# A change to a kernel

A Trainium2 kernel in Tile. Each change is traced through the code before it is run; then its result is given, and at the end why.

## The inputs

From the reference program:

~~~python
D_MODEL = 1024
BATCH = 1
SEQ = 256
DEPTH = 1
N_MIXERS = 4
EPS = 1e-6
CONV_WIDTH = 31
HGRN_EXPAND = 128
HGRN_HEADS = D_MODEL // HGRN_EXPAND
HGRN_CHUNK = 64
POOL_WINDOWS = (2, 4, 8, 16)
POOL_GROUPS = len(POOL_WINDOWS)
POOL_DIM = D_MODEL // POOL_GROUPS
SB_HEADS = 16
SB_HEAD_DIM = D_MODEL // SB_HEADS
SB_BLOCK = 128
MOE_GROUPS = 4
MOE_EXPERTS_PER_GROUP = 8
MOE_EXPERTS = MOE_GROUPS * MOE_EXPERTS_PER_GROUP
MOE_TOP_K = 2
MOE_HIDDEN = D_MODEL // 2
MOE_BLOCK = 128
DEPTH_2 = 2
N_A = DEPTH_2 // 2
N_B = DEPTH_2 - N_A
H_A = 16
NOPE_A = 64
ROPE_A = 32
V_A = 64
Q_LORA = 768
KV_LORA = 256
WIDTH_A = H_A * V_A
QBLOCK = 128
H_B = 16
HD_B = 64
WIDTH_B = H_B * HD_B
MOBA_BLOCK = 256
MOBA_TOPK = 3
QCHUNK = 8
THETA = 10000.0
LN_EPS = 1e-5
RMS_EPS = 1e-6
ALPHA = (2 * DEPTH_2) ** 0.25
BETA = (8 * DEPTH_2) ** (-0.25)
_drawn_inputs = setup_inputs
def setup_inputs(seed=0):
    out = dict(first_inputs(seed))
    for name, value in second_inputs(seed + 1).items():
        if name != "x":
            out[name + "_2"] = value
    return out
def setup_inputs(seed=0):
    import zlib
    import numpy as np
    out = dict(_drawn_inputs(seed))
    spreads = {}
    factors = {'ada_b': 3.007,
     'norm_mix_g': 5.403,
     'conv_b_in': 8.0,
     'conv_b_dw': 7.356,
     'conv_ln_g': 4.909,
     'conv_ln_b': 6.692,
     'moe_b_rg': 8.0,
     'moe_b_re': 8.0,
     'mla_q_norm_2': 8.0,
     'mla_kv_norm_2': 8.0}
    for name, (base, spread) in spreads.items():
        noise = np.random.default_rng([zlib.crc32(name.encode()), seed]).standard_normal(out[name].shape)
        drawn = base * np.exp(spread * noise) if base else spread * noise
        out[name] = __import__('jax').numpy.asarray(drawn.astype(out[name].dtype))
    for name, factor in factors.items():
        out[name] = (out[name] * factor).astype(out[name].dtype)
    return out
~~~

## The kernel

This version passes the check below. Parts that the changes do not touch are left out, as marked.

~~~python
from contextlib import ExitStack
import concourse.bass as bass
import concourse.tile as tile
from concourse import mybir
F32 = mybir.dt.float32
F32R = mybir.dt.float32r
I32 = mybir.dt.int32
AF = mybir.ActivationFunctionType
OP = mybir.AluOpType
AX = mybir.AxisListType
P = 128
T = 256
NT = 2
D = 1024
KD = 8
E = 32
FH = 512
CAP = 64
TAPS = 31
PADL = 31
UW = PADL + T
VW = 284
EPS = 1e-6
NH = 16
QL = 768
KVL = 256
RD = 32
ALPHA = 4.0 ** 0.25
LN_EPS = 1e-5
BIG = 1.0e30
V_C, V_AB, V_MIX, V_FFN, V_BIN, V_BDW, V_LNG, V_LNB, V_QN, V_KN, V_FIN = 0, 8, 56, 64, 72, 88, 96, 104, 112, 118, 120
V_ROWS = 128
W_LG, W_LB = 0, 8
C_ID, C_SLOT, C_SEL, C_TRI, C_ID4, C_I32, C_N = 0, 128, 192, 320, 448, 480, 512
T_MASK, T_COSA, T_SINA, T_COSB, T_SINB, T_R32, T_R64, T_COSK, T_SINK, T_N = (
    0, 256, 512, 768, 1024, 1280, 1408, 1536, 1600, 1664)
CONV_PE = (4, 5, 6, 7)
VV_N = (1, 2)
VV_ACT = [(n, b) for n in VV_N for b in range(4)]
WSP = 4
LN_DVE = tuple(range(8))
HALVED = (3,)
ADA_AT = (2, 8, 8, 8)
CONV = ((0,), (4,), (1,), (5,), (6,), (2, 3), (7,))
PRE = 2
LAST_CUT = 4
RING_A = 3
RING_B = 3
RING_D_AT = 2
RING_D = 2
OVF_AT = 20
TC_ACT = (1,3,5,7)
SPLIT_AHEAD = 2
TC_FIRST = 3
TC_TAGS = ("pt", "pt", "sc2", "sc3")
KR_ACT = 1
KN_ACT = (1, 3)
ROT_Q = ("pj","sc3")
ROT_KV = ("pj", "sc0", "sc3", "sc1")
ROT_Q0 = ("pj", "pj")
ROT_OUT = ("pj", "pj", "sc0", "sc1")
ROT_B = ("pj", "pj", "sc0", "sc1")
QC_ACT = (0,1)
SPLIT_FIRST = 2
SPLIT_EARLY = 2
GATE_A = ()
GATE_B = (0, 1)
OUT_A = 4, 1
OUT_B = 4, 2
WARM = 3
SPLIT_WAIT = 2
FIN_ACT = ((0, 1), (1, 0))
CQ_FIRST = 2
def pieces():
    out = []
    def add(shape, *key):
        out.append((key, shape))
    def add_ada(v):
        for h in range(2):
            add((KD, 512), "ada", v * D + h * 512)
    add_ada(1)
    add_ada(0)
    for q in range(4):
        add((KD, 512), "cwi", 256 * q)
    for v in (4, 3, 2, 5):
        add_ada(v)
    wo_at = len(out)
    for h in range(2):
        add((KD, 512), "cwo", 512 * h)
    moe_from = len(out)
    def add_moe(e, part):
        add(((KD, FH), (KD, FH), (4, D))[part], "moe", e, part)
# ... lines 93 to 115 left out
PIECES, WO_AT, MOE_FROM, MOE_TO = pieces()
class Weights:
    def __init__(self, nc, pools, ahead):
        self.nc, self.pools, self.ahead = nc, pools, ahead
        self.src, self.tiles, self.nload, self.nget, self.cap = [], [], 0, 0, 1 << 30
        self.named, self.cuts = {}, {}
    def add(self, ap, shape, pool=None):
        if pool is None:
            pool = self.pools.pop(0)
            self.pools.append(pool)
        self.src.append((ap, shape, pool))
    def fill(self, upto):
        while self.nload < min(upto, self.cap, len(self.src)):
            ap, shape, pool = self.src[self.nload]
            n = 1
            for s in shape:
                n *= s
            t = self.named.get(pool, pool).tile([P, 4096], F32, name="w", tag="w")
            v = t[:, :n]
            if len(shape) == 2:
                v = v.rearrange("p (a b) -> p a b", a=shape[0])
            elif len(shape) == 3:
                v = v.rearrange("p (a b c) -> p a b c", a=shape[0], b=shape[1])
            h = n // self.cuts.get(self.nload, 1)
            for i in range(0, n, h):
                self.nc.sync.dma_start(t[:, i:i + h], ap[:, i:i + h])
            self.tiles.append(v)
            self.nload += 1
    def peek(self, n):
        self.fill(self.nget + n + 1)
        return self.tiles[self.nget + n]
    def get(self):
        i = self.nget
        self.fill(i + 1 + self.ahead)
        self.nget += 1
        t = self.tiles[i]
        self.tiles[i] = None
        return t
def build(tc, A, out, dbg=None, stop=None):
# ... lines 155 to 157 left out
    PSUM = bass.MemoryType.PSUM
    def dump(name, t):
        if name in dbg:
            nc.sync.dma_start(dbg[name], t)
    def mm(o, l, r, start, stop):
        ins = nc.tensor.matmul(o, l, r, start=start, stop=stop)
        if pe_order:
            tc.keep_in_program_order(ins)
        return ins
    def tr(o, i):
        ins = nc.tensor.transpose(o, i, ident)
        if pe_order:
            tc.keep_in_program_order(ins)
    pe_order = []
    const = ctx.enter_context(tc.tile_pool(name="const", bufs=1))
    ring_a = ctx.enter_context(tc.tile_pool(name="ring_a", bufs=RING_A))
    ctxR, ctxE = ExitStack(), ExitStack()
    ring_b = ctxR.enter_context(tc.tile_pool(name="ring_b", bufs=RING_B))
# ... lines 176 to 183 left out
    W = Weights(nc, order, 2 * (RING_A + RING_B))
# ... lines 185 to 204 left out
    rt = ctxR.enter_context(tc.tile_pool(name="rt", bufs=1))
    ctxH = ExitStack()
    hx = ctxH.enter_context(tc.tile_pool(name="hx", bufs=1, side="right"))
    pre = ctxB.enter_context(tc.tile_pool(name="pre", bufs=1))
    cst = const.tile([P, C_SEL], F32, name="cst")
    cstp = pre.tile([P, C_N - C_SEL], F32, name="cstp")
    vec = const.tile([P, V_ROWS], F32, name="vec")
    x2 = pre.tile([P, NT, D], F32, name="x2")
    vraw = pre.tile([P, P], F32, name="vraw")
    nc.sync.dma_start(vraw, A["vecs"])
    nc.sync.dma_start(cst, A["cst"][:, :C_SEL])
    nc.sync.dma_start(cstp, A["cst"][:, C_SEL:])
    W.fill(1)
    nc.sync.dma_start(x2, A["x"][0].rearrange("(t p) d -> p t d", p=P))
    ident = cst[:, C_ID:C_ID + P]
    slot64 = cst[:, C_SLOT:C_SLOT + CAP]
    sel, tri, id4, i32 = (cstp[:, c - C_SEL:c - C_SEL + n] for c, n in ((C_SEL, P), (C_TRI, P), (C_ID4, 32), (C_I32, 32)))
    ones = pre.tile([P, P], F32, name="ones")
    nc.vector.memset(ones, 1.0)
    mean1 = pre.tile([P, P], F32, name="mean1")
    nc.vector.memset(mean1, 1.0 / D)
    crep = pre.tile([P, KD, 32], F32, name="crep")
    modc = const.tile([P, 48], F32, name="modc")
    zeros = pre.tile([P, 74], F32, name="zeros")
    nc.vector.memset(zeros, 0.0)
    aff = const.tile([P, 4, KD], F32, name="aff")
    small = const.tile([P, 16], F32, name="small")
    expn = const.tile([P, 8], F32, name="expn")
    nc.gpsimd.memset(expn, -0.5)
    def rsqrt(dst, ss, scale, eps):
        n = dst.shape[-1]
        nc.vector.tensor_scalar(dst, ss, scale, eps, op0=OP.mult, op1=OP.add)
        return nc.gpsimd.tensor_tensor(out=dst, in0=dst, in1=expn[:, :n], op=OP.pow)
    def split(hi, lo, src, eng=None):
        a = nc.scalar.copy(hi, src)
        return a, (eng or nc.vector).tensor_sub(lo, src, hi.bitcast(F32))
    def scaled_split(hi, lo, src, g):
        a = nc.scalar.activation(hi, src, AF.Identity, scale=g)
        return a, nc.vector.scalar_tensor_tensor(lo, src, g, hi.bitcast(F32), op0=OP.mult, op1=OP.subtract)
    def ada_part(psp, pool, ps=None):
        w = W.get()
        pt = psp.tile([P, 512], F32, name="adp", tag="adp")
        for k in range(KD):
            j = k % 4
            mm(pt[32 * j:32 * j + 32, :], crep[:, k, :], w[:, k, :], k < 4, k >= 4)
        if ps is None:
            ps = pool.tile([P, 512], F32, name="ads", tag="ads")
        nc.scalar.copy(ps, pt)
        return ps
    def ada_cols(v, psp, pool):
        for h in range(2):
            ps = ada_part(psp, pool)
            pc = psp.tile([P, 4, 4, 32], F32, name="adc", tag="adc")
            for q in range(4):
                nc.tensor.transpose(pc[:, q].rearrange("p j r -> p (j r)"), ps[:, P * q:P * q + P], ident)
            c = slice(8 * v + 4 * h, 8 * v + 4 * h + 4)
            nc.vector.reduce_sum(modc[:, c], pc[:, :, :, 0], axis=AX.X)
            nc.vector.tensor_add(modc[:, c], modc[:, c], vec[:, V_AB + 8 * v + 4 * h:V_AB + 8 * v + 4 * h + 4])
    def ada_row(v, h, ps, psp):
        pr = psp.tile([P, 512], F32, name="adr", tag="adr")
        mm(pr, sel, ps, True, False)
        for q in range(4):
            r = V_AB + 8 * v + 4 * h + q
            mm(pr[:, P * q:P * q + P], ident[:, r:r + 1].to_broadcast([P, P]), vraw, False, q == 3)
        nc.scalar.copy(ps, pr)
    wk = ctxB.enter_context(tc.tile_pool(name="wk", bufs=2))
    ctxP = ExitStack()
    xy = ctxP.enter_context(tc.tile_pool(name="xy", bufs=1))
    ctxV = ExitStack()
    cv = ctxV.enter_context(tc.tile_pool(name="cv", bufs=1))
    ctxS = ExitStack()
    wsp = ctxS.enter_context(tc.tile_pool(name="wsp", bufs=WSP))
    psA = ctxB.enter_context(tc.tile_pool(name="psA", bufs=1, space=PSUM))
    psU = ctxB.enter_context(tc.tile_pool(name="psU", bufs=2, space=PSUM))
    wr = pre.tile([P, KD, 36], F32, name="wr")
    br = pre.tile([P, 36], F32, name="br")
    wdw = pre.tile([P, KD, TAPS], F32, name="wdw")
    wcol = pre.tile([P, 256], F32, name="wcol")
    pv = psU.tile([P, P], F32, name="pv", tag="tp")
# ... lines 284 to 286 left out
    nc.vector.tensor_mul(small[:, 0:8], small[:, 0:8], vec[:, V_C:V_C + 8])
    nc.vector.tensor_copy(crep, small[:, 0:8].unsqueeze(2).to_broadcast([P, KD, 32]))
    W.fill(5)
    nc.sync.dma_start(wdw, A["wdw"])
    W.fill(6)
    nc.sync.dma_start(wcol, A["wcol"])
    nc.sync.dma_start(wr.rearrange("p k n -> p (k n)"), A["wr"])
    nc.sync.dma_start(br, A["br"].to_broadcast([P, 36]))
    sq = xy.tile([P, D], F32, name="sq", tag="up")
    st = pre.tile([P, 8], F32, name="st")
# ... lines 297 to 299 left out
    xn = xy.tile([P, NT, D], F32, name="xn", tag="y")
    for t in range(NT):
        nc.vector.tensor_scalar(xn[:, t, :], x2[:, t, :], st[:, 2 + t:3 + t], None, op0=OP.mult)
    def transpose_k(src, k):
        pt = psU.tile([P, T], F32, name="pt", tag="tp")
        for t in range(NT):
            nc.tensor.transpose(pt[:, P * t:P * t + P], src[:, t, P * k:P * k + P], ident)
        return pt
    ada_cols(1, psA, wk)
    xT = xy.tile([P, KD, T], F32, name="xT", tag="up")
# ... lines 310 to 315 left out
    def halves(w, c0):
        ws = []
        for i in range(2):
            wh = wsp.tile([P, 4, P], F32R, name="wh", tag="wh")
            wl = wsp.tile([P, 4, P], F32R, name="wl", tag="wl")
            split(wh, wl, w[:, 4 * i:4 * i + 4, c0:c0 + P])
            ws.append((wh, wl))
        return ws
    first = halves(W.peek(2), 0)
    ada_cols(0, psA, wk)
    hh = hx.tile([P, KD, T], F32R, name="hh")
    hl = hx.tile([P, KD, T], F32R, name="hl")
# ... lines 328 to 332 left out
    y = xy.tile([P, KD, T], F32, name="y", tag="y")
    def uproj(w, c0, ws=None):
        ws = ws or halves(w, c0)
        pu = psU.tile([P, T], F32, name="pu", tag="pu")
        n = 0
        for k in range(KD):
            wh, wl = ws[k // 4]
            for l, r in ((wh, hh), (wh, hl), (wl, hh)):
                mm(pu, l[:, k % 4, :], r[:, k, :], n == 0, n == 23)
                n += 1
        return pu
    def conv_taps(ms):
        for k in range(TAPS):
            for m in ms:
                u = up[:, m, k + 1:k + 1 + T]
                if k == 0:
                    nc.vector.tensor_scalar(y[:, m, :], u, wdw[:, m, 0:1], vec[:, V_BDW + m:V_BDW + m + 1],
                                            op0=OP.mult, op1=OP.add)
                else:
                    nc.vector.scalar_tensor_tensor(y[:, m, :], u, wdw[:, m, k:k + 1], y[:, m, :],
                                                   op0=OP.mult, op1=OP.add)
    def conv_pe(m, n):
        py = psU.tile([P, T], F32, name="py", tag="pu") if n else psA.tile([P, T], F32, name="py", tag="adr")
        cvp = (cv, cv2)[n % 2]
        vs, ws = [], []
        for b in range(4):
            bb = 4 * m + b
            vv = cvp.tile([P, VW], F32, name="vv", tag=f"vv{b}")
            if (n, b) in VV_ACT:
                for j in range(4):
                    nc.scalar.copy(vv[32 * j:32 * j + 32, :], up[32 * b:32 * b + 32, m, 3 - j:3 - j + VW])
            else:
                pvv = psU.tile([P, VW], F32, name="pvv", tag="tp")
                for j in range(4):
                    mm(pvv[32 * j:32 * j + 32, :], ident[:, 32 * b:32 * b + 32], up[:, m, 3 - j:3 - j + VW], True, True)
                nc.scalar.copy(vv, pvv)
            vs.append(vv)
            wb = cvp.tile([P, 8, 32], F32, name="wb", tag=f"wb{b}")
            nc.gpsimd.tensor_tensor(out=wb, in0=id4.unsqueeze(1).to_broadcast([P, 8, 32]),
                                    in1=wcol[:, bb * 8:bb * 8 + 8].unsqueeze(2).to_broadcast([P, 8, 32]),
                                    op=OP.mult)
            ws.append(wb)
        for g in range(8):
            for b in range(4):
                mm(py[32 * b:32 * b + 32, :], ws[b][:, g, :], vs[b][:, 28 - 4 * g:28 - 4 * g + T], g == 0, g == 7)
        nc.scalar.activation(y[:, m, :], py, AF.Identity, bias=vec[:, V_BDW + m:V_BDW + m + 1])
    up = None
    for q in range(4):
        w = W.get()
        for i in range(2):
# ... lines 383 to 385 left out
            if up is None:
                up = xy.tile([P, KD, UW], F32, name="up", tag="up")
                nc.gpsimd.memset(up[:, :, 0:PADL], 0.0)
            sg = wk.tile([P, T], F32, name="sg", tag="sg")
# ... lines 390 to 396 left out
    cv2 = ctxV.enter_context(tc.tile_pool(name="cv2", bufs=1))
    ring_c = ctxE.enter_context(tc.tile_pool(name="ring_c", bufs=1, side="right"))
# ... lines 399 to 401 left out
    mp = wk.tile([P, T], F32, name="mp", tag="mp", bufs=1)
    CONV_ORDER = [k for g in CONV for k in g]
    asum = wk.tile([P, T], F32, name="asum", tag="asum", bufs=1)
    ssum = wk.tile([P, T], F32, name="ssum", tag="ssum", bufs=1)
    def running_sum(i, acc, new, first):
        if i == first + 1:
            nc.gpsimd.tensor_add(acc, y[:, CONV_ORDER[first], :], new)
        elif i > first:
            nc.gpsimd.tensor_add(acc, acc, new)
    def products(col, src, stop):
        for t in range(NT):
            mm(pst[:, col + t:col + t + 1], src[:, P * t:P * t + P], mean1[:, 0:1], False, stop and t == NT - 1)
    def chunk_stats(i, k):
        nc.vector.tensor_sub(y[:, k, :], y[:, k, :], mp)
        if i < 6:
            s2 = ssum if i == 0 else wk.tile([P, T], F32, name="s2", tag="sg")
# ... lines 418 to 426 left out
        elif i > 5:
            s2 = wk.tile([P, T], F32, name="s2", tag="sg")
# ... lines 429 to 432 left out
    g2b = rt.tile([P, D], F32, name="g2b")
    def ada_at(i):
        if i == ADA_AT[0]:
            ada_cols(4, psA, wk)
            nc.vector.scalar_tensor_tensor(aff[:, 1, :], modc[:, 32:40], 1.0, vec[:, V_FFN:V_FFN + 8],
                                           op0=OP.add, op1=OP.mult)
        if i == ADA_AT[1]:
            ada_cols(3, psA, wk)
            sw = pre.tile([P, KD, 36], F32, name="sw")
            s36 = pre.tile([P, 36], F32, name="s36")
            nc.vector.tensor_tensor(out=sw, in0=wr, in1=modc[:, 24:32].unsqueeze(2).to_broadcast([P, KD, 36]), op=OP.mult)
            nc.vector.reduce_sum(s36, sw.rearrange("p k n -> p n k"), axis=AX.X)
            pc36 = psA.tile([P, 36], F32, name="pc36", tag="adc")
            mm(pc36, ones, s36, True, True)
            nc.vector.tensor_add(br, br, pc36)
            nc.vector.tensor_tensor(out=wr, in0=wr, in1=aff[:, 1, :].unsqueeze(2).to_broadcast([P, KD, 36]), op=OP.mult)
        if i == ADA_AT[2]:
            ada_cols(2, psA, wk)
        if i == ADA_AT[3]:
            for h in range(2):
                ada_part(psA, wk, g2b[:, 512 * h:512 * h + 512])
    i = 0
    for group in CONV:
        if group[0] in CONV_PE:
            conv_pe(group[0], CONV_PE.index(group[0]))
        else:
            conv_taps(group)
        for k in group:
            if i < PRE:
                running_sum(i, asum, y[:, k, :], 0)
            if i == PRE - 1:
                pmp = psA.tile([P, T], F32, name="pmp", tag="pmu")
                mm(pmp, mean1, asum, True, True)
                nc.scalar.mul(mp, pmp, float(KD) / PRE)
                del pmp
                pms = psA.tile([P, T], F32, name="pms", tag="pmu")
                pst = psA.tile([P, 4], F32, name="pst", tag="adr")
                mm(pst, ones, zeros[:, 0:4], True, False)
                for j in range(PRE):
                    chunk_stats(j, CONV_ORDER[j])
# ... lines 473 to 479 left out
    wsp = ctxP.enter_context(tc.tile_pool(name="wsp", bufs=WSP))
# ... lines 481 to 484 left out
    nc.vector.tensor_mul(st[:, 2:4], st[:, 2:4], st[:, 2:4])
    nc.vector.scalar_tensor_tensor(st[:, 0:2], st[:, 0:2], EPS, st[:, 2:4], op0=OP.add, op1=OP.subtract)
    nc.gpsimd.tensor_tensor(out=st[:, 0:2], in0=st[:, 0:2], in1=expn[:, 0:2], op=OP.pow)
    rst = wk.tile([P, T], F32, name="rst", tag="mp", bufs=1)
    for t in range(NT):
        nc.vector.tensor_scalar(rst[:, P * t:P * t + P], ident, st[:, t:t + 1], None, op0=OP.mult)
    prs = psA.tile([P, T], F32, name="prs", tag="adr")
    mm(prs, ones, rst, True, True)
    for k in range(KD):
        nc.vector.tensor_sub(y[:, k, :], y[:, k, :], pms)
    yh = xy.tile([P, KD, T], F32R, name="yh", tag="up")
    xt = ctxP.enter_context(tc.tile_pool(name="xt", bufs=1))
    yl = xt.tile([P, KD, T], F32R, name="yl")
    for k in range(KD):
        nc.vector.tensor_mul(y[:, k, :], y[:, k, :], prs)
        ys = wk.tile([P, T], F32, name="ysl", tag="ht")
        nc.scalar.activation(ys, y[:, k, :], AF.Silu, scale=vec[:, V_LNG + k:V_LNG + k + 1],
                             bias=vec[:, V_LNB + k:V_LNB + k + 1])
        if k in LN_DVE:
            nc.vector.tensor_copy(yh[:, k, :], ys)
            nc.vector.tensor_sub(yl[:, k, :], ys, yh[:, k, :].bitcast(F32))
        else:
            split(yh[:, k, :], yl[:, k, :], ys)
    ada_at(KD)
    x2T = y
    pl = psA.tile([P, 74], F32, name="pl", tag="pmu")
    mm(pl, ones, zeros, True, False)
    def wout(ms, wss):
        parts = []
        for m, ws in zip(ms, wss):
            parts.append((ws, psU.tile([P, T], F32, name="po", tag="pu")))
        for k in range(KD):
            for ws, po in parts:
                wh, wl = ws[k // 4]
                mm(po, wh[:, k % 4, :], yh[:, k, :], k == 0, False)
                mm(po, wh[:, k % 4, :], yl[:, k, :], False, False)
                mm(po, wl[:, k % 4, :], yh[:, k, :], False, k == KD - 1)
        return [q[1] for q in parts]
    def before(m):
        nc.scalar.copy(x2T[:, m, :], transpose_k(x2, m))
    def residual(m, po):
        nc.vector.scalar_tensor_tensor(x2T[:, m, :], po, modc[:, 16 + m:17 + m], x2T[:, m, :], op0=OP.mult, op1=OP.add)
    def after(m):
        s2 = qsum if m == 0 else wk.tile([P, T], F32, name="s2", tag="sg")
        nc.scalar.activation(s2, x2T[:, m, :], AF.Square)
        if 0 < m < KD - 1:
            nc.gpsimd.tensor_add(qsum, qsum, s2)
        for t in range(NT):
            mm(pl[:, 36 * t:36 * t + 36], x2T[:, m, P * t:P * t + P], wr[:, m, :], False, False)
        if m >= KD - 2:
            for t in range(NT):
                mm(pl[:, 72 + t:73 + t], (qsum if m == KD - 2 else s2)[:, P * t:P * t + P], ones[:, 0:1], False,
                   m == KD - 1 and t == NT - 1)
        pt = psU.tile([P, NT, P], F32, name="pt", tag="tp")
        for t in range(NT):
            nc.tensor.transpose(pt[:, t, :], x2T[:, m, P * t:P * t + P], ident)
        nc.scalar.copy(x2[:, :, P * m:P * m + P], pt)
    qsum = wk.tile([P, T], F32, name="qsum", tag="ssum", bufs=1)
# ... lines 543 to 561 left out
    dump("x2", x2)
    del yh, yl, y, x2T
    ctxP.close()
    xs = ctxE.enter_context(tc.tile_pool(name="xs", bufs=1, side="right"))
    ring_d = ctxE.enter_context(tc.tile_pool(name="ring_d", bufs=RING_D, side="right"))
# ... lines 567 to 569 left out
    rsqrt(st[:, 6:8], pl[:, 72:74], 1.0 / D, EPS)
    nc.scalar.activation(expn[:, 4:5], st[:, 6:7], AF.Exp, scale=0.0)
    rs2 = rt.tile([P, NT], F32, name="rs2")
    nc.vector.tensor_copy(rs2, st[:, 6:8])
    xh2 = xs.tile([P, NT, D], F32R, name="xh2")
    xl2 = xs.tile([P, NT, D], F32R, name="xl2")
    for t in range(NT):
        nc.scalar.activation(xh2[:, t, :], x2[:, t, :], AF.Identity, scale=rs2[:, t:t + 1])
        nc.vector.scalar_tensor_tensor(xl2[:, t, :], x2[:, t, :], rs2[:, t:t + 1], xh2[:, t, :].bitcast(F32),
                                       op0=OP.mult, op1=OP.subtract)
    lg = pre.tile([P, NT, 36], F32, name="lg")
# ... lines 581 to 583 left out
    posp = rt.tile([P, NT, E], F32, name="posp")
    G = rt.tile([P, NT, E], F32, name="G")
    r1 = pre.tile([P, NT, 16], F32, name="r1")
# ... lines 587 to 589 left out
    g4 = pre.tile(B4, F32, name="g4")
    eq4 = pre.tile(B4, F32, name="eq4")
    em = pre.tile(B32, F32, name="em")
    t32 = pre.tile(B32, F32, name="t32")
    oh1 = pre.tile(B32, F32, name="oh1")
    oh2 = pre.tile(B32, F32, name="oh2")
    def first_max(val, n, mx, oh, tmp):
        b = [P, NT, n]
        nc.vector.reduce_max(mx, val, axis=AX.X)
        nc.vector.tensor_tensor(out=tmp, in0=val, in1=mx.to_broadcast(b), op=OP.is_lt)
        nc.vector.scalar_tensor_tensor(tmp, tmp, 64.0, i32[:, 0:n].unsqueeze(1).to_broadcast(b),
                                       op0=OP.mult, op1=OP.add)
        nc.vector.tensor_reduce(out=r1[:, :, 15:16], in_=tmp, op=OP.min, axis=AX.X)
        nc.vector.tensor_tensor(out=oh, in0=tmp, in1=r1[:, :, 15:16].to_broadcast(b), op=OP.is_equal)
# ... lines 604 to 619 left out
    nc.vector.tensor_mul(r1[:, :, 6:7], r1[:, :, 5:6], r1[:, :, 4:5])
    nc.vector.tensor_tensor(out=G, in0=oh1, in1=r1[:, :, 5:6].to_broadcast(B32), op=OP.mult)
    nc.vector.tensor_tensor(out=t32, in0=oh2, in1=r1[:, :, 6:7].to_broadcast(B32), op=OP.mult)
    nc.vector.tensor_add(G, G, t32)
    nc.vector.tensor_add(oh1, oh1, oh2)
    pp = psA.tile([P, NT, E], F32, name="pp", tag="adc")
    mm(pp[:, 0, :], tri, oh1[:, 0, :], True, True)
    mm(pp[:, 1, :], ones, oh1[:, 0, :], True, False)
    mm(pp[:, 1, :], tri, oh1[:, 1, :], False, True)
    nc.vector.scalar_tensor_tensor(posp, pp, 1.0, oh1, op0=OP.add, op1=OP.mult)
    for h in range(2):
        ada_row(5, h, g2b[:, 512 * h:512 * h + 512], psA)
# ... lines 632 to 634 left out
    ring_f = ctxE.enter_context(tc.tile_pool(name="ring_f", bufs=1, side="right"))
# ... lines 636 to 644 left out
    mo = ctxC.enter_context(tc.tile_pool(name="mo", bufs=1))
    pacc = ctxC.enter_context(tc.tile_pool(name="pacc", bufs=1, space=PSUM))
    pme = ctxC.enter_context(tc.tile_pool(name="pme", bufs=2, space=PSUM))
    acc = [[pacc.tile([P, 512], F32, name=f"acc{t}{j}") for j in range(2)] for t in range(NT)]
    def one_hots(n, pcol, slots, tag="oh"):
        oh = mo.tile([P, NT, n, CAP], F32R, name="oh", tag=tag)
        for t in range(NT):
            for i in range(n):
                nc.vector.tensor_scalar(oh[:, t, i], slots, pcol(i, t), None, op0=OP.is_equal)
        return oh
    def gather(oh, xg, ks, w, pg=None):
        if pg is None:
            pg = pme.tile([P, 512], F32, name="pg", tag="x")
# ... lines 658 to 672 left out
    ig = mo.tile([P, P + 4 * E], F32R, name="ig")
# ... lines 674 to 678 left out
    def scatter_matrix(oh, e):
        pt = pme.tile([P, NT, P + 2 * E], F32, name="pt2", tag="x")
# ... lines 681 to 684 left out
        se = mo.tile([P, 2, T], F32R, name="se")
        gs = mo.tile([P, 2], F32, name="gs", tag="gs", bufs=2)
# ... lines 687 to 695 left out
    def gated_scatter_matrix(pc, gc, slots):
        pt = pme.tile([P, T], F32, name="pt3", tag="x")
        for t in range(NT):
            go = mo.tile([P, 2, CAP], F32, name="go", tag="hid")
            for i in range(2):
                nc.vector.tensor_scalar(go[:, i], slots, pc[:, t:t + 1], gc[:, t:t + 1], op0=OP.is_equal, op1=OP.mult)
            tr(pt[:, P * t:P * t + P], go.rearrange("p e s -> p (e s)"))
            del go
        se = mo.tile([P, T], F32, name="sef", tag="se")
        nc.scalar.copy(se, pt)
        return se
    def proj_in(pgu, i, xs, w, k0=0, n=KD):
        for k in range(k0, k0 + n):
            for j in range(2):
                mm(pgu[64 * j:64 * j + 64, 256 * i:256 * i + 256], xs(k), w[:, k - k0, 256 * j:256 * j + 256],
                   k == 0, k == KD - 1)
    def hidden(pgu):
        hid = mo.tile([P, 256], F32, name="hid", tag="hid")
        nc.scalar.activation(hid, pgu[:, 0:256], AF.Silu)
        nc.vector.tensor_mul(hid, pgu[:, 256:512], hid)
        return hid
    def hidden_t(hid):
        pt = pme.tile([P, 256], F32, name="pth", tag="x")
        for q in range(2):
            tr(pt[:, P * q:P * q + P], hid[:, P * q:P * q + P])
        hT = mo.tile([P, 2, 2, CAP], F32, name="hTe", tag="hTe")
        nc.vector.tensor_copy(hT, pt.rearrange("p (q j s) -> p q j s", q=2, j=2))
        return hT
    def proj_out(hT, swap, w, between=None):
        pys = pme.tile([P, 512], F32, name="pys", tag="x")
        for c in range(4):
            j, q = c // 2, c % 2
            if c == 2 and between is not None:
                between()
            for i in range(2):
                o = 512 * (i ^ swap)
                mm(pys[64 * i:64 * i + 64, :], hT[:, q, j, :], w(c, o), c == 0, c == 3)
        return pys
    def overflow():
        with tc.For_i(0, E, 1) as e:
            pc = mo.tile([P, NT], F32, name="pc", tag="pc")
            gc = mo.tile([P, NT], F32, name="gc", tag="gc")
# ... lines 738 to 740 left out
            def part(n, k, c=0):
                wt = mo.tile([P, 512], F32, name="wo", tag="yh1")
                q = (D * k + c) if n == 2 else 512 * k
                nc.gpsimd.dma_start(wt, A["moe"][bass.ds(e, 1), n, :, q:q + 512].rearrange("o p n -> p (o n)"))
                return wt
            so = mo.tile([P, CAP], F32, name="so", tag="so")
            xg = mo.tile([P, KD, CAP], F32, name="xgo", tag="yl0")
            for r in range(1, T // CAP):
# ... lines 749 to 752 left out
                pgu = pme.tile([P, 512], F32, name="pgu", tag="x")
# ... lines 754 to 759 left out
                ys = mo.tile([P, 512], F32, name="yse", tag="yh0")
# ... lines 761 to 768 left out
    def scatter(item, t, first, last, js=(1, 0)):
        for j in js:
            for q in range(2):
                ins = mm(acc[t][j], item[0][:, j, P * t:P * t + P], item[1][j][q], first and q == 0, last and q == 1)
        return ins
    def start(e, xg, i, pgu, w, half=None):
        k0, n = (0, KD) if half is None else (KD // 2 * half, KD // 2)
        proj_in(pgu, i, lambda k: xg[:, k, CAP * (e % 4):CAP * (e % 4) + CAP], w[:, k0:k0 + n], k0, n)
    def group(e):
        return (one_hots(4, lambda i, t: posp[:, t, e + i:e + i + 1], slot64),
                mo.tile([P, KD, 4 * CAP], F32, name="xg", tag="xg"))
    def most_slots(mxi):
        mx = mo.tile([P, 2], F32, name="mx")
        nc.vector.reduce_max(mx[:, 0:1], posp.rearrange("p t e -> p (t e)"), axis=AX.X)
        pm = pme.tile([1, P], F32, name="pm", tag="x")
        nc.tensor.transpose(pm, mx[:, 0:1], ident)
        nc.vector.reduce_max(mx[0:1, 1:2], pm, axis=AX.X)
        nc.vector.tensor_copy(mxi, mx[0:1, 1:2])
    mxi = rt.tile([1, 1], I32, name="mxi")
# ... lines 788 to 792 left out
    def ahead():
        nonlocal hn
        hn = hidden_t(hid)
    def put():
        for t in range(NT):
            scatter(done, t, e < 4, False)
    for e in range(E):
        if e == OVF_AT:
            put()
        if e == OVF_AT:
# ... lines 803 to 806 left out
            rd = mo.tile([P, NT], F32, name="rd")
            nc.vector.reciprocal(rd, rs2)
            dg = mo.tile([P, 2, NT, P], F32R, name="dg", tag="yt")
# ... lines 810 to 816 left out
        if e == 0:
            pgu = pme.tile([P, 512], F32, name="pgu", tag="pgu")
# ... lines 819 to 824 left out
        if e + 1 < E:
            pgu = pme.tile([P, 512], F32, name="pgu", tag="pgu")
# ... lines 827 to 832 left out
        if e % 2 == 0:
# ... lines 834 to 842 left out
            y = [[mo.tile([P, 512], F32R, name=f"y{q}{j}", tag=f"y{q}{j}") for q in "hl"] for j in range(2)]
# ... lines 844 to 851 left out
        yt = mo.tile([P, 512], F32, name="yt", tag="yt")
# ... lines 853 to 865 left out
    xq = ctxD.enter_context(tc.tile_pool(name="xq", bufs=1, side="right"))
    x2 = xq.tile([P, NT, D], F32, name="x3")
    sp = ctxD.enter_context(tc.tile_pool(name="sp", bufs=4, side="right"))
    class Splits:
        def __init__(self):
            self.plan, self.ready, self.held, self.n = [], [], {}, 0
            self.after = ()
        def add(self, piece, view, shape):
            self.plan.append((piece, view, shape))
        def make(self):
# ... lines 876 to 888 left out
            h = sp.tile([P, 1024], F32R, name="sh", tag="sh")[:, :m].rearrange(pat, **kw)
            l = sp.tile([P, 1024], F32R, name="sl", tag="sl")[:, :m].rearrange(pat, **kw)
# ... lines 891 to 895 left out
        def get(self):
            while self.n < len(self.plan) and len(self.ready) <= SPLIT_AHEAD:
                self.make()
            return self.ready.pop(0)
    S = Splits()
    def plan_chunks(piece, cs, k=KD):
        for c in cs:
            S.add(piece, lambda w, c=c: w[:, :, P * c:P * c + P], (k, P))
    def plan_rows(piece, n):
        for k0 in range(0, KD, 2):
            S.add(piece, lambda w, k0=k0: w[:, k0:k0 + 2, :], (2, n))
    def plan_kv(c, s_):
        S.add("ukv", lambda w: w.rearrange("p k (h s d) -> p k h s d", s=2, d=64)[:, :, 8 * c:8 * c + 8, s_, :],
              (2, 8, 64))
    def plan_q(i):
        for c in (2, 0, 1):
            S.add(f"uq{i}", lambda w, c=c: (w.rearrange("p k (h d) -> p k h d", d=96)[:, :, :, 64:96] if c == 2 else
                                            w.rearrange("p k (h d) -> p k h d", d=96)[:, :, 2 * c:2 * c + 2, 0:64]),
                  (6, 4, 32) if c == 2 else (6, 2, 64))
# ... lines 915 to 943 left out
    pw = pme.tile([P, 512], F32, name="pw", tag="pgu")
# ... lines 945 to 948 left out
    junk = mo.tile([P, KD, 4 * CAP], F32, name="junk", tag="xg")[:, 0:2].rearrange("p a b -> p (a b)")
    sts = const.tile([P, 16], F32, name="sts")
# ... lines 951 to 964 left out
    S.after = (a, v)[:SPLIT_WAIT]
# ... lines 966 to 975 left out
    tl = ctxD.enter_context(tc.tile_pool(name="tl", bufs=1))
    t8 = ctxD.enter_context(tc.tile_pool(name="t8", bufs=7))
    tw = ctxD.enter_context(tc.tile_pool(name="tw", bufs=2))
    ps = ctxD.enter_context(tc.tile_pool(name="ps", bufs=1, space=PSUM))
    tbl = tl.tile([P, T_N], F32, name="tbl")
    nc.scalar.dma_start(tbl, A["tbl"])
    one1 = tl.tile([P, 1], F32, name="one1")
    nc.vector.memset(one1, 1.0)
    v2 = tl.tile([P, 32], F32, name="v2")
    v2r = tl.tile([32, P], F32, name="v2r")
    nc.scalar.dma_start(v2r, A["vecs2"])
    def tab(a, n=T):
        return tbl[:, a:a + n]
    def rows(*aps):
        t = big("rows", shape=(2, D))
        for i, ap in enumerate(aps):
            nc.scalar.dma_start(t[:, i, :], ap.to_broadcast([P, D]))
        return t
    def big(name, dt=F32, shape=(KD, T)):
        return t8.tile([P, *shape], dt, name=name, tag="t8")
    def to_channels(ts, src, g_col, b_col, hi, lo):
        c = slice(P * ts[0], P * ts[-1] + P)
        n = P * len(ts)
        for k in range(KD):
            tag = TC_TAGS[k % len(TC_TAGS)]
            pt = ps.tile([P, n], F32, name="pt", tag=tag, bufs=2 if tag == "pt" else 1)
# ... lines 1002 to 1007 left out
            xf = tw.tile([P, n], F32, name="xf", tag="xf")
# ... lines 1009 to 1017 left out
    def accumulator(n):
        tag = rotation.pop(0)
        rotation.append(tag)
        return ps.tile([P, n], F32, name="pj", tag=tag, bufs=2 if tag == "pj" else 1)
    def proj_t(wh, wl, kk, xh, xl):
        po = accumulator(T)
        for k in range(kk):
            mm(po, wh(k), xh[:, k, :], k == 0, False)
            mm(po, wh(k), xl[:, k, :], False, False)
            mm_last[:] = mm(po, wl(k), xh[:, k, :], False, k == kk - 1),
        return po
    mm_last = []
    def chunk_t(kk, xh, xl, pat=None):
        wh, wl = S.get()
        if pat is not None:
            wh, wl = wh.rearrange(pat), wl.rearrange(pat)
        return proj_t(lambda k: wh[:, k], lambda k: wl[:, k], kk, xh, xl)
# ... lines 1035 to 1038 left out
        def part(t, po, cols, k0, wh, wl):
            c = slice(P * t, P * t + P)
            for k in range(2):
                q = k0 + k
                mm(po, xh[:, q, c], wh[:, k, cols], q == 0, False)
                mm(po, xl[:, q, c], wh[:, k, cols], False, False)
                mm(po, xh[:, q, c], wl[:, k, cols], False, q == KD - 1)
# ... lines 1046 to 1050 left out
        ws = [S.get() for i in range(held)]
# ... lines 1052 to 1056 left out
    def rope_end():
        dst, raw, rh, rl, rot, cos, sin = ropes.pop(0)
        pr = ps.tile([P, T], F32, name="pr", tag="pt", bufs=2)
# ... lines 1060 to 1065 left out
        t1 = tw.tile([P, T], F32, name="t1", tag="xf")
# ... lines 1067 to 1072 left out
    def rope_flush():
        while ropes:
            rope_end()
    spare = [0, 1, 2]
    def rope_t(dst, pin, rot, cos, sin):
        raw = tw.tile([P, T], F32, name="raw", tag="raw")
        nc.scalar.copy(raw, pin)
        rh = rl = None
        if rot.dtype == F32R:
            spare.append(spare.pop(0))
            rh, rl = (cqh[:, 2 * spare[0] + i] for i in range(2))
            split(rh, rl, raw)
        ropes.append((dst, raw, rh, rl, rot, cos, sin))
        if len(ropes) > 1:
            rope_end()
    mask = tab(T_MASK)
    def scores(q, k):
        sc = [ps.tile([P, 384], F32, name=f"sc{h}", tag=f"sc{h}") for h in range(4)]
        for t in range(NT):
            n = P * (t + 1)
            o = P * t
            for h in range(4):
                mm(sc[h][:, o:o + n], q(h)[:, P * t:P * t + P], k(h)[:, 0:n], True, True)
        return sc
    def softmax(t, sc, scale, nscale):
        n = P * (t + 1)
        o = P * t
        sm = tw.tile([P, 4, n], F32, name="sm", tag=f"sm{t}")
        st = tw.tile([P, 16], F32, name="st", tag="st", bufs=4)
# ... lines 1102 to 1109 left out
        return sm, st
    def exps(t, sm, st, scale):
        for h in range(4):
            nc.scalar.activation(sm[:, h, :], sm[:, h, :], AF.Exp, bias=st[:, 4 + h:5 + h],
                                 scale=scale if isinstance(scale, float) else scale[:, t:t + 1],
                                 accum_out=st[:, 8 + h:9 + h])
        nc.vector.reciprocal(st[:, 12:16], st[:, 8:12])
    def attend(i, probs, v, sgate, ogh, ogl):
        pts = [tw.tile([P, 384], F32, name="pT", tag="pT", bufs=4) for j in range(4)]
        for t in range(NT):
# ... lines 1120 to 1122 left out
            for kc in range(t + 1):
                pt = ps.tile([P, 4, P], F32, name="ptp", tag="pt", bufs=2)
# ... lines 1125 to 1132 left out
        for c in range(2):
            po = ps.tile([P, T], F32, name="po", tag="pt", bufs=2)
# ... lines 1135 to 1141 left out
            og = tw.tile([P, T], F32, name="og", tag="xf")
            nc.vector.tensor_mul(og, po, sgate[:, c, :])
            split(ogh[:, cc, :], ogl[:, cc, :], og)
    def mixer(xh, xl, queries, keys, v, scale, nscale, ogh, ogl, gate_first):
# ... lines 1146 to 1148 left out
        for i in range(4):
# ... lines 1150 to 1152 left out
            sg = tw.tile([P, 2, T], F32, name="sg", tag="sg")
# ... lines 1154 to 1168 left out
    def out_norm(xtok, ogh, ogl, write, held, cut):
        z = big("z", shape=(NT, D))
        bs = tw.tile([P, NT, 2 * cut, 6], F32, name="bs", tag="bs")
        mv = tw.tile([P, NT, 2], F32, name="mv", tag="mv")
        rs = tw.tile([P, NT, 2], F32, name="rs", tag="rs")
# ... lines 1174 to 1210 left out
    cqh = tl.tile([P, 6, T], F32R, name="cqh")
    cql = tl.tile([P, 6, T], F32R, name="cql")
    sqq = big("sqq", shape=(6, T))
    def latent_q(i):
        pq = chunk_t(KD, xh, xl)
        scaled_split(cqh[:, i, :], cql[:, i, :], pq, vec[:, V_QN + i:V_QN + i + 1])
        nc.scalar.activation(sqq[:, i, :], pq, AF.Square)
        if 0 < i < 5:
            nc.gpsimd.tensor_add(sqq[:, 0, :], sqq[:, 0, :], sqq[:, i, :])
    for i in range(CQ_FIRST):
        latent_q(i)
    ckh = tl.tile([P, 2, T], F32R, name="ckh")
    ckl = tl.tile([P, 2, T], F32R, name="ckl")
    for k in range(2):
        pt = ps.tile([P, T], F32, name="ptc", tag="pt", bufs=2)
# ... lines 1226 to 1229 left out
    kr4 = tl.tile([P, NT, 3, RD], F32, name="kr4")
    nc.vector.tensor_copy(kr4, kr3.unsqueeze(2).to_broadcast([P, NT, 3, RD]))
    ptk = ps.tile([P, T], F32, name="ptk", tag="sc2")
# ... lines 1233 to 1262 left out
    with tc.issue_after(pn_last.ins):
        pst = ps.tile([P, 8], F32, name="pst", tag="pt", bufs=2)
# ... lines 1265 to 1267 left out
        rq = tl.tile([P, 2 * NT], F32, name="rq")
# ... lines 1269 to 1284 left out
    pv2 = ps.tile([P, 32], F32, name="pv2", tag="pt", bufs=2)
# ... lines 1286 to 1288 left out
    def mla_q(i):
        qc = tw.tile([P, 4, T], F32, name="qc", tag="qn")
# ... lines 1291 to 1306 left out
    def write4(t, z, mu, rs):
        r, nmr = rs[:, 0:1], rs[:, 1:2]
        nc.vector.scalar_tensor_tensor(nmr, mu, -1.0, r, op0=OP.mult, op1=OP.mult)
        for q in range(4):
            c = slice(256 * q, 256 * q + 256)
            if q % 2:
                a = nc.scalar.activation(x4n[:, t, c], z[:, c], AF.Identity, scale=r, bias=nmr)
            else:
                v = nc.vector.tensor_scalar(x4n[:, t, c], z[:, c], mu, r, op0=OP.subtract, op1=OP.mult)
        return a, v
# ... lines 1317 to 1330 left out
    def values(h):
        pvv = proj_tok(512, xh, xl)
        for t in range(NT):
            nc.scalar.mul(v[:, t, 512 * h:512 * h + 512], pvv[t][0], 0.5)
# ... lines 1335 to 1341 left out
    def moba_q(i):
        qn = tw.tile([P, 2, T], F32, name="qn", tag="qn")
        for c in range(2):
            rope_t([qn[:, c, :]], chunk_t(KD, xh, xl), r64, tab(T_COSB), tab(T_SINB))
        return lambda h: qn[64 * (h % 2):64 * (h % 2) + 64, h // 2, :]
# ... lines 1347 to 1368 left out
def host(inputs):
# ... lines 1370 to 1376 left out
    a["vecs"] = np.ascontiguousarray(np.concatenate(rows, 0))
    a["vecs2"] = np.ascontiguousarray(np.concatenate([f["ln_g_2"].reshape(16, P), f["ln_b_2"].reshape(16, P)], 0))
    w = f["conv_w_dw"][0]
    a["wdw"] = np.ascontiguousarray(w.reshape(TAPS, KD, P).transpose(2, 1, 0))
    lag = np.concatenate([w[::-1], np.zeros((1, D), w.dtype)], 0)
    a["wcol"] = np.ascontiguousarray(lag.reshape(8, 4, 32, 32).transpose(1, 3, 2, 0).reshape(P, 256))
    wr = np.concatenate([f["moe_w_rg"][0], f["moe_w_re"][0]], 1)
    a["wr"] = np.ascontiguousarray(wr.reshape(KD, P, 36).transpose(1, 0, 2).reshape(P, KD * 36))
    a["br"] = np.ascontiguousarray(np.concatenate([f["moe_b_rg"][0], f["moe_b_re"][0]], 0).reshape(1, 36))
    cst = np.zeros((P, C_N), np.float32)
    cst[:, C_ID:C_ID + P] = np.eye(P)
    cst[::32, C_SEL:C_SEL + P] = 1.0
    cst[:, C_TRI:C_TRI + P] = np.triu(np.ones((P, P)), 1)
    cst[:, C_ID4:C_ID4 + 32] = np.tile(np.eye(32), (4, 1))
    cst[:, C_I32:C_I32 + 32] = np.arange(32)
    cst[:, C_SLOT:C_SLOT + CAP] = np.arange(1, CAP + 1)
    a["cst"] = cst
    tb = np.zeros((P, T_N), np.float32)
    m = np.zeros((P, T), np.float32)
    m[:, P:] = np.where(np.arange(P)[None, :] <= np.arange(P)[:, None], 0.0, -BIG)
    tb[:, T_MASK:T_MASK + T] = m
    pos = np.arange(T, dtype=np.float32)
    for dim, cc, ss, rr in ((RD, T_COSA, T_SINA, T_R32), (64, T_COSB, T_SINB, T_R64)):
# ... lines 1400 to 1403 left out
        tb[:, cc:cc + T] = np.tile(cos.T, (P // dim, 1))
        tb[:, ss:ss + T] = np.tile(sin.T, (P // dim, 1))
# ... lines 1406 to 1434 left out
def kernel(**inputs):
# ... lines 1436 to 1440 left out
    aps = {n: nc.dram_tensor("in_" + n, v.shape, mybir.dt.from_np(v.dtype), kind="ExternalInput").ap()
           for n, v in arrays.items()}
    out = nc.dram_tensor("out", (T, D), F32, kind="ExternalOutput").ap()
# ... lines 1444 to 1448 left out
~~~

## The check

Each version is built for the chip and then run in the instruction-level simulator with its race detector on. The run must end, and the outputs must be finite and agree with the reference within bounds. A version can fail by a data race, a semaphore race, a deadlock, NaN or inf, wrong values, a read of memory that it has not written, or a refusal by the build. The simulator fills memory that was never written with NaN and refuses most reads of bytes that still belong to an earlier tile. Tile gives a tile its slot at its first write; tiles of one tag take their slots in the order in which the code first writes them, while other ready work may be reordered; a deadlock over slots is found when the kernel is built.

## Change 1, to the kernel above

~~~diff
--- before.py
+++ after.py
@@ -31,18 +31,18 @@
 V_C, V_AB, V_MIX, V_FFN, V_BIN, V_BDW, V_LNG, V_LNB, V_QN, V_KN, V_FIN = 0, 8, 56, 64, 72, 88, 96, 104, 112, 118, 120
 V_ROWS = 128
 W_LG, W_LB = 0, 8
-C_ID, C_SLOT, C_SEL, C_TRI, C_ID4, C_I32, C_N = 0, 128, 192, 320, 448, 480, 512
+C_ID, C_SLOT, C_SEL, C_TRI, C_I32, C_N = 0, 128, 192, 320, 448, 480
 T_MASK, T_COSA, T_SINA, T_COSB, T_SINB, T_R32, T_R64, T_COSK, T_SINK, T_N = (
     0, 256, 512, 768, 1024, 1280, 1408, 1536, 1600, 1664)
 CONV_PE = (4, 5, 6, 7)
 VV_N = (1, 2)
 VV_ACT = [(n, b) for n in VV_N for b in range(4)]
 WSP = 4
-LN_DVE = tuple(range(8))
+LN_DVE = ()
 HALVED = (3,)
-ADA_AT = (2, 8, 8, 8)
+ADA_AT = (2, 3)
 CONV = ((0,), (4,), (1,), (5,), (6,), (2, 3), (7,))
-PRE = 2
+PRE = 1
 LAST_CUT = 4
 RING_A = 3
 RING_B = 3
@@ -82,11 +82,12 @@
     add_ada(0)
     for q in range(4):
         add((KD, 512), "cwi", 256 * q)
-    for v in (4, 3, 2, 5):
+    for v in (4, 3, 2):
         add_ada(v)
     wo_at = len(out)
     for h in range(2):
         add((KD, 512), "cwo", 512 * h)
+    add_ada(5)
     moe_from = len(out)
     def add_moe(e, part):
         add(((KD, FH), (KD, FH), (4, D))[part], "moe", e, part)
@@ -218,7 +219,7 @@
     nc.sync.dma_start(x2, A["x"][0].rearrange("(t p) d -> p t d", p=P))
     ident = cst[:, C_ID:C_ID + P]
     slot64 = cst[:, C_SLOT:C_SLOT + CAP]
-    sel, tri, id4, i32 = (cstp[:, c - C_SEL:c - C_SEL + n] for c, n in ((C_SEL, P), (C_TRI, P), (C_ID4, 32), (C_I32, 32)))
+    sel, tri, i32 = (cstp[:, c - C_SEL:c - C_SEL + n] for c, n in ((C_SEL, P), (C_TRI, P), (C_I32, 32)))
     ones = pre.tile([P, P], F32, name="ones")
     nc.vector.memset(ones, 1.0)
     mean1 = pre.tile([P, P], F32, name="mean1")
@@ -252,8 +253,12 @@
         nc.scalar.copy(ps, pt)
         return ps
     def ada_cols(v, psp, pool):
+        for h in ada_halves(v, psp, pool):
+            pass
+    def ada_halves(v, psp, pool):
         for h in range(2):
             ps = ada_part(psp, pool)
+            yield h
             pc = psp.tile([P, 4, 4, 32], F32, name="adc", tag="adc")
             for q in range(4):
                 nc.tensor.transpose(pc[:, q].rearrange("p j r -> p (j r)"), ps[:, P * q:P * q + P], ident)
@@ -279,7 +284,6 @@
     wr = pre.tile([P, KD, 36], F32, name="wr")
     br = pre.tile([P, 36], F32, name="br")
     wdw = pre.tile([P, KD, TAPS], F32, name="wdw")
-    wcol = pre.tile([P, 256], F32, name="wcol")
     pv = psU.tile([P, P], F32, name="pv", tag="tp")
     nc.tensor.transpose(pv, vraw, ident)
     nc.vector.tensor_copy(vec, pv)
@@ -289,7 +293,6 @@
     W.fill(5)
     nc.sync.dma_start(wdw, A["wdw"])
     W.fill(6)
-    nc.sync.dma_start(wcol, A["wcol"])
     nc.sync.dma_start(wr.rearrange("p k n -> p (k n)"), A["wr"])
     nc.sync.dma_start(br, A["br"].to_broadcast([P, 36]))
     sq = xy.tile([P, D], F32, name="sq", tag="up")
@@ -354,9 +357,10 @@
     def conv_pe(m, n):
         py = psU.tile([P, T], F32, name="py", tag="pu") if n else psA.tile([P, T], F32, name="py", tag="adr")
         cvp = (cv, cv2)[n % 2]
-        vs, ws = [], []
+        vs = []
+        wb = cvp.tile([P, 4, 8, 32], F32, name="wb")
+        nc.scalar.dma_start(wb.rearrange("p b g c -> p (b g c)"), A["wbd"][n])
         for b in range(4):
-            bb = 4 * m + b
             vv = cvp.tile([P, VW], F32, name="vv", tag=f"vv{b}")
             if (n, b) in VV_ACT:
                 for j in range(4):
@@ -367,14 +371,9 @@
                     mm(pvv[32 * j:32 * j + 32, :], ident[:, 32 * b:32 * b + 32], up[:, m, 3 - j:3 - j + VW], True, True)
                 nc.scalar.copy(vv, pvv)
             vs.append(vv)
-            wb = cvp.tile([P, 8, 32], F32, name="wb", tag=f"wb{b}")
-            nc.gpsimd.tensor_tensor(out=wb, in0=id4.unsqueeze(1).to_broadcast([P, 8, 32]),
-                                    in1=wcol[:, bb * 8:bb * 8 + 8].unsqueeze(2).to_broadcast([P, 8, 32]),
-                                    op=OP.mult)
-            ws.append(wb)
         for g in range(8):
             for b in range(4):
-                mm(py[32 * b:32 * b + 32, :], ws[b][:, g, :], vs[b][:, 28 - 4 * g:28 - 4 * g + T], g == 0, g == 7)
+                mm(py[32 * b:32 * b + 32, :], wb[:, b, g, :], vs[b][:, 28 - 4 * g:28 - 4 * g + T], g == 0, g == 7)
         nc.scalar.activation(y[:, m, :], py, AF.Identity, bias=vec[:, V_BDW + m:V_BDW + m + 1])
     up = None
     for q in range(4):
@@ -446,11 +445,6 @@
             mm(pc36, ones, s36, True, True)
             nc.vector.tensor_add(br, br, pc36)
             nc.vector.tensor_tensor(out=wr, in0=wr, in1=aff[:, 1, :].unsqueeze(2).to_broadcast([P, KD, 36]), op=OP.mult)
-        if i == ADA_AT[2]:
-            ada_cols(2, psA, wk)
-        if i == ADA_AT[3]:
-            for h in range(2):
-                ada_part(psA, wk, g2b[:, 512 * h:512 * h + 512])
     i = 0
     for group in CONV:
         if group[0] in CONV_PE:
@@ -458,11 +452,9 @@
         else:
             conv_taps(group)
         for k in group:
-            if i < PRE:
-                running_sum(i, asum, y[:, k, :], 0)
             if i == PRE - 1:
                 pmp = psA.tile([P, T], F32, name="pmp", tag="pmu")
-                mm(pmp, mean1, asum, True, True)
+                mm(pmp, mean1, y[:, k, :], True, True)
                 nc.scalar.mul(mp, pmp, float(KD) / PRE)
                 del pmp
                 pms = psA.tile([P, T], F32, name="pms", tag="pmu")
@@ -482,6 +474,9 @@
     wo_parts = [halves(wo, P * m) for m in range(2)]
     del wo
     nc.vector.tensor_copy(st[:, 0:4], pst)
+    pe_order.append(1)
+    gate1 = ada_halves(2, psA, wk)
+    next(gate1)
     nc.vector.tensor_mul(st[:, 2:4], st[:, 2:4], st[:, 2:4])
     nc.vector.scalar_tensor_tensor(st[:, 0:2], st[:, 0:2], EPS, st[:, 2:4], op0=OP.add, op1=OP.subtract)
     nc.gpsimd.tensor_tensor(out=st[:, 0:2], in0=st[:, 0:2], in1=expn[:, 0:2], op=OP.pow)
@@ -490,6 +485,8 @@
         nc.vector.tensor_scalar(rst[:, P * t:P * t + P], ident, st[:, t:t + 1], None, op0=OP.mult)
     prs = psA.tile([P, T], F32, name="prs", tag="adr")
     mm(prs, ones, rst, True, True)
+    for h in gate1:
+        pass
     for k in range(KD):
         nc.vector.tensor_sub(y[:, k, :], y[:, k, :], pms)
     yh = xy.tile([P, KD, T], F32R, name="yh", tag="up")
@@ -505,7 +502,6 @@
             nc.vector.tensor_sub(yl[:, k, :], ys, yh[:, k, :].bitcast(F32))
         else:
             split(yh[:, k, :], yl[:, k, :], ys)
-    ada_at(KD)
     x2T = y
     pl = psA.tile([P, 74], F32, name="pl", tag="pmu")
     mm(pl, ones, zeros, True, False)
@@ -559,6 +555,10 @@
         after(m - 1)
     del w
     after(KD - 1)
+    for h in range(2):
+        ada_part(psA, wk, g2b[:, 512 * h:512 * h + 512])
+    for h in range(2):
+        ada_row(5, h, g2b[:, 512 * h:512 * h + 512], psA)
     dump("x2", x2)
     del yh, yl, y, x2T
     ctxP.close()
@@ -573,10 +573,12 @@
     nc.vector.tensor_copy(rs2, st[:, 6:8])
     xh2 = xs.tile([P, NT, D], F32R, name="xh2")
     xl2 = xs.tile([P, NT, D], F32R, name="xl2")
-    for t in range(NT):
+    for t in (1, 0):
         nc.scalar.activation(xh2[:, t, :], x2[:, t, :], AF.Identity, scale=rs2[:, t:t + 1])
-        nc.vector.scalar_tensor_tensor(xl2[:, t, :], x2[:, t, :], rs2[:, t:t + 1], xh2[:, t, :].bitcast(F32),
-                                       op0=OP.mult, op1=OP.subtract)
+    def rest_of_rows(t, eng):
+        return eng.scalar_tensor_tensor(xl2[:, t, :], x2[:, t, :], rs2[:, t:t + 1], xh2[:, t, :].bitcast(F32),
+                                        op0=OP.mult, op1=OP.subtract)
+    rest_of_rows(1, nc.gpsimd)
     lg = pre.tile([P, NT, 36], F32, name="lg")
     for t in range(NT):
         nc.vector.scalar_tensor_tensor(lg[:, t, :], pl[:, 36 * t:36 * t + 36], st[:, 6 + t:7 + t], br, op0=OP.mult, op1=OP.add)
@@ -622,13 +624,12 @@
     nc.vector.tensor_tensor(out=t32, in0=oh2, in1=r1[:, :, 6:7].to_broadcast(B32), op=OP.mult)
     nc.vector.tensor_add(G, G, t32)
     nc.vector.tensor_add(oh1, oh1, oh2)
+    tc.keep_in_program_order(rest_of_rows(0, nc.vector))
     pp = psA.tile([P, NT, E], F32, name="pp", tag="adc")
     mm(pp[:, 0, :], tri, oh1[:, 0, :], True, True)
     mm(pp[:, 1, :], ones, oh1[:, 0, :], True, False)
     mm(pp[:, 1, :], tri, oh1[:, 1, :], False, True)
     nc.vector.scalar_tensor_tensor(posp, pp, 1.0, oh1, op0=OP.add, op1=OP.mult)
-    for h in range(2):
-        ada_row(5, h, g2b[:, 512 * h:512 * h + 512], psA)
     dump("posp", posp)
     dump("G", G)
     ctxB.close()
@@ -1379,7 +1380,12 @@
     w = f["conv_w_dw"][0]
     a["wdw"] = np.ascontiguousarray(w.reshape(TAPS, KD, P).transpose(2, 1, 0))
     lag = np.concatenate([w[::-1], np.zeros((1, D), w.dtype)], 0)
-    a["wcol"] = np.ascontiguousarray(lag.reshape(8, 4, 32, 32).transpose(1, 3, 2, 0).reshape(P, 256))
+    lag = lag.reshape(8, 4, KD, 4, 32)
+    wbd = np.zeros((len(CONV_PE), 4, 32, 4, 8, 32), np.float32)
+    for n, m in enumerate(CONV_PE):
+        for c in range(32):
+            wbd[n, :, c, :, :, c] = lag[:, :, m, :, c].transpose(1, 2, 0)
+    a["wbd"] = wbd.reshape(len(CONV_PE), P, 1024)
     wr = np.concatenate([f["moe_w_rg"][0], f["moe_w_re"][0]], 1)
     a["wr"] = np.ascontiguousarray(wr.reshape(KD, P, 36).transpose(1, 0, 2).reshape(P, KD * 36))
     a["br"] = np.ascontiguousarray(np.concatenate([f["moe_b_rg"][0], f["moe_b_re"][0]], 0).reshape(1, 36))
@@ -1387,7 +1393,6 @@
     cst[:, C_ID:C_ID + P] = np.eye(P)
     cst[::32, C_SEL:C_SEL + P] = 1.0
     cst[:, C_TRI:C_TRI + P] = np.triu(np.ones((P, P)), 1)
-    cst[:, C_ID4:C_ID4 + 32] = np.tile(np.eye(32), (4, 1))
     cst[:, C_I32:C_I32 + 32] = np.arange(32)
     cst[:, C_SLOT:C_SLOT + CAP] = np.arange(1, CAP + 1)
     a["cst"] = cst
~~~

### Trace

1. The hunks, in order.
 - Constants: `C_ID4` goes, `C_I32` becomes 448..480, `C_N` 480. `LN_DVE=()`, `ADA_AT=(2,3)`, `PRE` 2→1. `CONV` and `CONV_PE` stay.
 - `pieces`: ada 5 moves after the two cwo pieces.
 - `cstp` views: `id4` is dropped.
 - `ada_cols` becomes a generator driver over `ada_halves` (tags adp, adc, ads).
 - `wcol` and its DMA are removed.
 - `conv_pe`: `wb` is one [P,4,8,32] tile in `cvp`, loaded from `A["wbd"][n]` on the scalar queue.
 - `ada_at`: the branches for index 2 and 3 go.
 - Conv loop: `running_sum(..., asum, ...)` goes; `pmp` reads `y[:, k, :]`.
 - `pe_order.append(1)` and the halves of ada 2 surround `prs`; `ada_at(KD)` is removed.
 - ada 5 and `ada_row` move to just after `after(KD - 1)`.
 - `xl2` is made by GpSimd (t=1) and by Vector later (t=0).
 - Host: `wbd` replaces `wcol`; the id4 columns go.

2. Constants. `cstp` is [P, C_N-C_SEL] = 288 columns. sel is 0..128, tri 128..256, i32 256..288. The host fills `cst[:, C_I32:C_I32 + 32]` = 448..480 of a 480-wide array. All in bounds, and every byte comes from the two `cst` DMAs.

3. Does `wbd` hold the old values? Old: `lag.reshape(8,4,32,32).transpose(1,3,2,0)` gave row 32j+c, column 8·bb+g, and `id4` kept only c'=c, with bb=4m+b. New: `lag[:, :, m, :, c]` is (g,j,b); transposing by (1,2,0) gives (j,b,g). The target `wbd[n, :, c, :, :, c]` has the axes (j,b,g). For n=0, m=4, b=0 the old bb is 16, and 16 = 4·4+0 is the same flat channel block. The reshape to (4,128,1024) matches `"p b g c -> p (b g c)"`. `wb[:, b, g, :]` is [128,32] contiguous, as before. Size 4·8·32·4 = 4096 bytes, equal to the four old 1024-byte tiles. The values agree.

4. `wb` reuse. n=0 and n=2 share the `cv` slot, n=1 and n=3 the `cv2` slot. The DMA of n=2 must wait for the matmuls of n=0; Tile makes that wait. It holds provided the matmuls of n=0 can run, which step 6 takes up.

5. Statistics seed. Old: `running_sum` added chunks 0 and 4 into `asum`, and `mp` was scaled by 8/2. New: `mm(pmp, mean1, y[:, k, :], True, True)` with k = 0 and a scale of 8/1. `mp` is only a provisional mean that chunk_stats subtracts, so one chunk serves. `asum` is allocated but has no printed writer now.

6. When does the `i == PRE - 1` block now run, and which PSUM slots does it take? `psA` has `bufs=1`, so each tag has one slot.
 - Trip 1: `group=(0,)`. 0 is not in `CONV_PE`, so `conv_taps((0,))` runs. Then k=0, i=0: `i == PRE - 1` is 0 == 0, true. `pmp` takes pmu and is released after `mp`; `pms` takes pmu; `pst = psA.tile([P, 4], F32, name="pst", tag="adr")` is first written at once by `mm(pst, ones, zeros[:, 0:4], True, False)`. The single adr slot is now held by `pst`.
 - Trip 2: `group=(4,)`. `CONV_PE.index(4)` is 0, so `conv_pe(4, 0)` runs, and `py = psU.tile(...) if n else psA.tile([P, T], F32, name="py", tag="adr")` picks the adr slot for n=0. Its first write is the matmul with g=0, b=0.
 - In the old version, with PRE=2, the block ran at i=1, after `conv_pe(4, 0)` had been written out by `nc.scalar.activation(y[:, m, :], py, ...)`. py came first and `pst` second in that slot.

7. Can `pst` be released before `py` needs its slot? The last printed access to `pst` is `nc.vector.tensor_copy(st[:, 0:4], pst)`, after the whole conv loop. Before it, `products` accumulates into `pst` with start False, closing with `stop and t == NT - 1`. The copy must follow those products by data dependence. Some of the products take squared sums: for i<6 through the `ssum` path, for i>5 through an own `s2`. chunk_stats is partly left out, but its first line `nc.vector.tensor_sub(y[:, k, :], y[:, k, :], mp)` reads every chunk, and chunk 4 is processed at i=1, inside the i<6 group that shares `ssum`.

8. Does anything else break the chain? A second route also closes it: chunk 6 is `conv_pe(6, 2)`, whose `vv0..3` and `wb` lie in `cv` with one buffer. Their first writes wait for the n=0 matmuls, which write `py` and wait for adr. So chunks 4 and 6 cannot be made, while the layer norm statistics in `pst` need all eight. The cycle is: `py`(n=0) first write → release of `pst` → copy to `st` → products → statistics of chunk 4 → `y[:, 4, :]` → activation reading `py`. Swapping first writes is not open to the scheduler: tiles of one tag are first written in code order, and `pst` precedes `py`. The cycle is on every schedule.

9. Remaining places: weight order. Gets now go ada 4 (i=2), ada 3 (i=3), ada 2 (`gate1`), cwo, ada 5, which is the order in `pieces`. The line that makes `wo` before ada 2 is left out; whether it indexes by `WO_AT` or a fixed peek cannot be told. `for h in gate1` resumes after the first yield, finishes half 0, then runs half 1 and its columns, so both halves of `modc[:, 16:24]` are written before `residual`.

10. ada 5 and `ada_row`: `g2b` is written by `ada_part`, then read by `mm(pr, sel, ps, True, False)` and rewritten by the copy. `sel`, `vraw` and `ident` are still open, and `prs` has left adr by then.

11. `rest_of_rows(1, nc.gpsimd)` has SBUF operands only: `x2`, `rs2`, `xh2`, `xl2`. The Trainium skill's PSUM page bars GpSimd from PSUM, and none of these lies there. For t=0 Vector writes its own row half; `xh2` for both t is written earlier by ScalarE.

12. Weighing. The `wbd` layout, the constants and the new GpSimd operands hold. The fault is the adr slot: moving `PRE` to 1 puts the first write of `pst` ahead of the n=0 `py` in a one-slot tag, and `pst` cannot be freed without that `py`. It is certain and would be found at scheduling, before any value could go wrong. The forecast is a slot deadlock at build time.

Verdict before the run: it deadlocks (chance of passing: 3 in 100).

### Result

The version was refused by the build.

~~~text
ValueError: I-1922: Engine Pool is invalid for TensorScalarPtr instruction. Must be DVE. A scalar_tensor_tensor runs only on the Vector engine (DVE), and the compiler refuses the program. Use nc.vector.scalar_tensor_tensor
  line 1450, in kernel: build(tc, aps, out)
  line 581, in build: rest_of_rows(1, nc.gpsimd)
  line 579, in rest_of_rows: return eng.scalar_tensor_tensor(xl2[:, t, :], x2[:, t, :], rs2[:, t:t + 1], xh2[:, t, :].bitcast(F32),
~~~

## Trying a fix

The message refuses `rest_of_rows(1, nc.gpsimd)`: inside it `eng.scalar_tensor_tensor` becomes a TensorScalarPtr on Pool, an instruction that only Vector takes. Step 11 checked the operands' memory, not the opcode. The change's new call set it off. It needs the Vector engine, as the t=0 call has, which keeps one rounding path into the F32R `xl2`. No other printed call puts this opcode on Pool. The refusal came while instructions were being written, before slots were allotted, so the fault of steps 6 to 8 remains: `PRE = 1` writes `pst` into the only `adr` slot before `conv_pe(4, 0)` writes `py`, while the last read of `pst` needs chunk 4. That `py` must use another tag; `pu` has two slots and already serves n = 1 to 3.

~~~diff
--- before.py
+++ after.py
@@ -356,5 +356,5 @@
                                                    op0=OP.mult, op1=OP.add)
     def conv_pe(m, n):
-        py = psU.tile([P, T], F32, name="py", tag="pu") if n else psA.tile([P, T], F32, name="py", tag="adr")
+        py = psU.tile([P, T], F32, name="py", tag="pu")
         cvp = (cv, cv2)[n % 2]
         vs = []
@@ -579,5 +579,5 @@
         return eng.scalar_tensor_tensor(xl2[:, t, :], x2[:, t, :], rs2[:, t:t + 1], xh2[:, t, :].bitcast(F32),
                                         op0=OP.mult, op1=OP.subtract)
-    rest_of_rows(1, nc.gpsimd)
+    rest_of_rows(1, nc.vector)
     lg = pre.tile([P, NT, 36], F32, name="lg")
     for t in range(NT):
~~~

Vector accepts the refused opcode, and `xh2` is written before either call. With `py` in `pu`, chunk 4 no longer waits for `pst`; the earlier `pu` tiles end with the input projection, so the two slots turn over. No tag or buffer is added, hence PSUM use stays equal. The remaining risk lies in left-out lines: how `wo` is picked from the reordered pieces, and what the statistics expect of `asum`. A pass is likely. Chance of passing: 80 in 100.

The patched version passed the check.

The run confirms that both edits together pass the check; the patched version was not run on a chip. The patch cures the refusal for the check. It gives up the Pool share of the `xl2` work, so both rows are now on Vector. `split`, which takes an `eng`, shows another place: scale first, then leave Pool a `tensor_sub`. Neither edit was tested alone, so the run does not show that the `py` edit was needed; the try's sentence that the fault of steps 6 to 8 remains is an inference from the printed code. The try's forecast left `wo` and `asum` open because their lines are left out.

## Why change 1 failed

The rule that decides the case comes from the message: a `scalar_tensor_tensor` has one legal engine, wherever its operands lie. It applies when the call is traced in `build`, whatever the schedule or data. Before change 1 the same expression was called on `nc.vector`, which is what protected it.

A second rule bears on the `adr` slot, though no run showed a fault there: in a tag with one slot, a tile written first must be releasable without the tile that waits behind it. With `PRE = 2` the n=0 `py` came before `pst`, and that order protected the old version.

On a chip. The build refuses this version, so no program exists and nothing reaches a chip.

The trace in hindsight. Step 11 went wrong. It asked only whether Pool's operands lay in PSUM, and assumed that an instruction with SBUF operands may run on any engine. The printed code gave a sign: every other `scalar_tensor_tensor` is called on `nc.vector`, while Pool's printed compute is `memset`, `tensor_add` and `tensor_tensor`.

Step 12 then named the deadlock of steps 6 to 8 as the fault, called it certain and forecast it as the result; that forecast was wrong. The refusal comes while the kernel is traced, before scheduling, so the deadlock was never reached. Recounted, it still looks likely, but no run showed it: the patched version takes `py` off `adr` in the same patch as the engine change.

To carry over. When a change moves an instruction to another engine, check that this engine may run that very instruction as well as where its operands lie; a `scalar_tensor_tensor` belongs to Vector only. A refusal met while an instruction is traced comes before any slot deadlock found by scheduling.
